# A change to a kernel

A Trainium2 kernel in raw Bass. Each change is traced through the code before it is run; then its result is given, and at the end why.

## The inputs

From the reference program:

~~~python
D_MODEL = 1024
BATCH = 1
SEQ = 512
DEPTH = 1
CHUNK = 64
N_LEFT_CHUNKS = 8
BAND = (N_LEFT_CHUNKS + 1) * CHUNK
ATT_HEADS = 8
ATT_HEAD_DIM = 64
D_ATT = ATT_HEADS * ATT_HEAD_DIM
D_CONV = D_MODEL // 2
CONV_WIDTH = 3
MAX_REL = 128
N_REL = 2 * MAX_REL + 1
EPS = 1e-6
NEG_BIG = -1e30
IN_SIZES = (D_ATT, D_ATT, D_ATT, D_ATT, D_CONV, D_CONV, D_CONV, D_CONV, D_MODEL, D_MODEL)
IN_COLS = sum(IN_SIZES)
IN_SPLITS = tuple(int(s) for s in np.cumsum(IN_SIZES)[:-1])
DEPTH_2 = 2
HEAD_DIM = 128
N_HEADS_A = 4
A_WIDTH = N_HEADS_A * HEAD_DIM
IDX_HEADS = 8
IDX_DIM = 64
IDX_TOPK_MAX = 256
N_HEADS_B = 4
GLA_DK = 64
GLA_DV = 128
GLA_GATE_RANK = 16
GLA_TAU = 16.0
B_WIDTH = N_HEADS_B * GLA_DV
N_HEADS_C = 8
C_WIDTH = N_HEADS_C * HEAD_DIM
SB_QBLOCK = 128
ROPE_THETA = 500000.0
ROPE_FRACTION = 4
D_FF = 4 * D_MODEL
N_EVEN = (DEPTH_2 + 1) // 2
N_ODD = DEPTH_2 // 2
AB_PROJ = sum(AB_SIZES)
_drawn_inputs = setup_inputs
def setup_inputs(seed=0):
    out = dict(first_inputs(seed))
    for name, value in second_inputs(seed + 1).items():
        if name != "x":
            out[name + "_2"] = value
    return out
def setup_inputs(seed=0):
    import zlib
    import numpy as np
    out = dict(_drawn_inputs(seed))
    spreads = {}
    factors = {'rel_bias': 4.642,
     'conv_b': 4.54,
     'gq_a_2': 8.0,
     'gk_a_2': 8.0,
     'b_gate_2': 2.978,
     'g_gla_2': 6.639,
     'gq_c_2': 8.0,
     'gk_c_2': 8.0}
    for name, (base, spread) in spreads.items():
        noise = np.random.default_rng([zlib.crc32(name.encode()), seed]).standard_normal(out[name].shape)
        drawn = base * np.exp(spread * noise) if base else spread * noise
        out[name] = __import__('jax').numpy.asarray(drawn.astype(out[name].dtype))
    for name, factor in factors.items():
        out[name] = (out[name] * factor).astype(out[name].dtype)
    return out
~~~

## The kernel

This version passes the check below. Parts that the changes do not touch are left out, as marked.

~~~python
from contextlib import ExitStack
import numpy as np
import concourse.bass as bass
from concourse import mybir
P = 128
S = 512
D = 1024
KC = D // P
NT = S // P
TW = 256
CH = 64
NCH = S // CH
EPS = 1e-6
NEG = -1e30
INVALID = -3.0e38
TAKEN = -3.4e38
TOPK = 128
F = mybir.dt.float32
R = mybir.dt.float32r
ALU = mybir.AluOpType
# ... lines 21 to 27 stand in the diff
for _n, _i, _nt, _nb in STAGES:
    TILE0[_n], BLOCK0[_n] = _t, _b
    _t += _i * _nt
    _b += _i * _nb
N_TILES = _t + _t % 2
PER = {n: (nt, nb) for n, _, nt, nb in STAGES}
(G_NORM, G_FINAL, G_MIX0, G_FFN0, G_MIX1, G_FFN1) = range(0, 48, 8)
CW0, CW1, CW2, CB = 48, 52, 56, 60
GQA, GKA, GGLA, GQC, GKC, BGATE, NPAR = 64, 65, 66, 67, 68, 69, 71
C_ID, C_P, C_GM, NSMALL = 0, 128, 256, 384
# ... lines 38 to 44 left out
class Step:
    def __init__(self, name, i):
        self.i, (self.nt, self.nb) = i, PER[name]
        self.t0, self.b0 = TILE0[name], BLOCK0[name]
        if isinstance(i, int):
            self.t0, self.b0, self.i = self.t0 + i * self.nt, self.b0 + i * self.nb, None
    def _at(self, base, per):
        return base if self.i is None else self.i * per + base
    def tile(self, k):
        return self._at(self.t0 + k, self.nt)
    def slot(self, k):
        return (self.t0 + k) % 2
    def tile_use(self, k):
        assert self.i is None or self.nt % 2 == 0
        return self._at((self.t0 + k) // 2, self.nt // 2)
    def bank(self, k):
        return (self.b0 + k) % 2
    def block_use(self, k):
        return self._at((self.b0 + k) // 2, self.nb // 2)
class Tally:
    def __init__(self, eng, sem):
        self.eng, self.sem, self.done, self.k, self.i, self.per = eng, sem, 0, 0, None, 0
    def loop(self, i, per):
        self.i, self.per, self.k = i, per, 0
    def end(self, n):
        assert self.k == self.per, (self.k, self.per)
        self.done, self.i, self.k = self.done + n * self.per, None, 0
    def step(self, ins):
        ins.then_inc(self.sem, 1)
        if self.i is None:
            self.done += 1
            self.eng.wait_ge(self.sem, self.done)
# ... lines 77 to 83 stand in the diff
        def sem(name):
            return ctx.enter_context(nc.semaphore(name))
        raw = [sb(f"raw{s}", [P, KC, TW]) for s in range(2)]
        wh = [sb(f"wh{s}", [P, KC, TW], R) for s in range(2)]
        wl = [sb(f"wl{s}", [P, KC, TW], R) for s in range(2)]
        h = sb("h", [P, KC, S])
# ... lines 90 to 93 left out
        mh, ml, oh, ol = ch, cl, nh, nl
        wide = sb("wide", [P, 16, S])
        tmp = sb("tmp", [P, 8, S])
# ... lines 97 to 100 left out
        fb = sb("fb", [P, 2, S])
        extra = sb("extra", [P, 516])
        small = sb("small", [P, NSMALL])
        par = sb("par", [P, NPAR])
        wg = Sb[:, 1024:1280]
# ... lines 106 to 108 left out
        SbB = sb("SbB", [P, 1280])
        PTB = sb("PTB", [P, 1280])
        cols = sb("cols", [P, 48])
        iw = sb("iw", [P, NT, 8])
        top8 = sb("top8", [P, 3, 8])
        ps = {b: ctx.enter_context(nc.psum_tensor(f"ps_{b}", [P, S], F))
              for b in ("G0", "G1", "C0", "C1", "C2", "AV", "ST", "SX")}
        ident = small[:, C_ID:C_ID + P]
        bias = tabs[:].rearrange("p a n -> p (a n)").rearrange("p (h n) -> p h n", h=8)
        nmax, ssum, rsum, eps_c, one_r = cols[:, 0:4], cols[:, 4:8], cols[:, 8:12], cols[:, 12:13], cols[:, 13:14]
        gq_scaled = cols[:, 14:15]
        rt = cols[:, 24:28]
        gain2 = sb("gain2", [P, KC])
# ... lines 122 to 127 stand in the diff
        raw_half = [sem(f"raw_half{s}") for s in range(2)]
        half_hi, half_lo = sem("half_hi"), sem("half_lo")
        w_hi, w_lo = sem("w_hi"), sem("w_lo")
        done = {b: sem(f"done_{b}") for b in ps}
        moved = {b: sem(f"moved_{b}") for b in ps}
        consts_set, dve_set = sem("consts_set"), sem("dve_set")
        pool_step = sem("pool_step")
        dve_step, act_step = sem("dve_step"), sem("act_step")
        tanh_set, v_set = sem("tanh_set"), sem("v_set")
        s_max, s_exp, s_rec, p_ready = sem("s_max"), sem("s_exp"), sem("s_rec"), sem("p_ready")
        cat_lo, y_lo, hid_sq, hid_hi, hid_lo = (sem(n) for n in ("cat_lo", "y_lo", "hid_sq", "hid_hi", "hid_lo"))
        h_final = sem("h_final")
        sq_ready, sq_added, sq_used, acc_set = (sem(n) for n in ("sq_ready", "sq_added", "sq_used", "acc_set"))
        masks_set = sem("masks_set")
        r_set, carried = sem("r_set"), sem("carried")
        st_x, st_y, st_applied = sem("st_x"), sem("st_y"), sem("st_applied")
        n_f, n_hi, n_lo = sem("n_f"), sem("n_hi"), sem("n_lo")
# ... lines 145 to 150 stand in the diff
        stored = sem("stored")
        def passed(eng, sem_, n):
            eng.wait_ge(sem_, n + 1)
        use, count = {}, {}
        def book(bank, key):
            use[key] = (bank, count.get(bank, 0))
            count[bank] = count.get(bank, 0) + 1
# ... lines 158 to 168 left out
        def mix_use(i, bank, n):
            return i * (3 if bank == "AV" else 2) + (n + (bank in ("C0", "C1", "SX")))
# ... lines 171 to 173 left out
        book("SX", ("rt", 0))
        for half in range(2):
            book(f"C{half}", ("v", half))
        for i in range(4):
            for b in MIX[0] + MIX[1]:
                for n in range(3 if b == "AV" else 2):
                    assert b == "ST" or count.get(b, 0) == mix_use(i, b, n)
# ... lines 181 to 189 stand in the diff
                book(f"C{n % 3}", ("idx", n))
            book("C0", ("turnk", p))
            if p == 0:
                for n in range(17, 19):
                    book(f"C{n % 3}", ("idx", n))
            book("C1", ("state", p, 0))
            book("C2", ("state", p, 1))
# ... lines 197 to 225 left out
        def settled(eng, key):
            b, n = use[key]
            passed(eng, moved[b], n + 1)
        def stands(eng, st, k):
            passed(eng, moved[f"G{st.bank(k)}"], st.block_use(k) + 1)
        def ready(eng, key):
            b, n = use[key]
            passed(eng, done[b], n + 1)
        def release(ins, key):
            ins.then_inc(moved[use[key][0]], 1)
        def bank_of(key):
            return ps[use[key][0]]
# ... lines 238 to 249 left out
        GAIN = [par[:, b:b + KC] for b in (G_NORM, G_FINAL)] + [gain2] + [par[:, b:b + KC] for b in (G_FFN0, G_MIX1, G_FFN1)]
        tabA = (tabs[:, 0, :], tabs[:, 1, :])
        tabI = (tabs[:, 2, :], tabs[:, 3, :])
# ... lines 253 to 258 left out
        def _(sp):
            def load(slot, tile):
                sp.dma_start(raw[slot][:].rearrange("p k n -> p (k n)"),
                             wst[tile].rearrange("a p n -> (a p) n") if not isinstance(tile, int)
                             else wst[tile]).then_inc(raw_full[slot], 16)
            def load_half(s, a):
                sem_ = raw_full[s] if a else raw_half[s]
                w = KC * TW // 2
                sp.dma_start(raw[s][:, a * KC // 2:(a + 1) * KC // 2, :].rearrange("p k n -> p (k n)"),
                             wst[s][:, a * w:(a + 1) * w]).then_inc(sem_, 16)
            load_half(0, 0)
            sp.dma_start(par[:], par_d).then_inc(par_in, 16)
            for k in range(KC):
                if k == 2:
                    load_half(0, 1)
                sp.dma_start(h[:, k, :], xT[k * P:(k + 1) * P, :]).then_inc(h_in[k], 16)
            load_half(1, 0)
            load_half(1, 1)
            sp.dma_start(small[:], small_d).then_inc(loaded, 16)
            sp.dma_start(bias, rb_d.rearrange("h p n -> p h n")).then_inc(loaded, 16)
            far = rb_d[:, P - 1:P, 0:1].rearrange("h a b -> (a b) h").to_broadcast([P, 8])
            with nc.allow_non_contiguous_dma(reason="eight words to each partition"):
                sp.dma_start(bfar, far).then_inc(loaded, 16)
            HALF = TILE0["join1"] // 2
            def pair(i):
                for s in range(2):
                    sp.wait_ge(w_lo, i * 2 + (s - 1))
                    load(s, bass.ds(i * 2 + s, 1))
            with sp.Fori(1, HALF + 1) as i:
                pair(i)
# ... lines 289 to 295 stand in the diff
            ready(sp, ("gout", 1, 1))
            sp.dma_start(tabs[:, 0:2, :], tab_d[0:2].rearrange("a p n -> p a n")).then_inc(tables_in, 16)
            sp.dma_start(small[:, C_P:C_P + 2 * P], swap_d).then_inc(tables_in, 16)
            with sp.Fori(GLA_END, N_TILES // 2) as i:
                pair(i)
            for k in range(KC):
                stands(sp, Step("ffn1", 3), 8 + k)
                sp.dma_start(out[k * P:(k + 1) * P, :], h[:, k, :]).then_inc(stored, 16)
            sp.wait_ge(stored, 16 * KC)
        @block.tensor
        def _(pe):
            mm = nc.tensor.matmul
            booked = {}
            def take(key):
                b, n = use[key]
                assert booked.get(b, 0) == n, (key, booked.get(b, 0), n)
                booked[b] = n + 1
                passed(pe, moved[b], n)
# ... lines 314 to 316 left out
            def give_block(ins, st, k):
                ins.then_inc(done[f"G{st.bank(k)}"], 1)
            def need_tile(st, k):
                pe.wait_ge(w_lo, st.tile(k) + 1)
            def three(o, ah, al, bh, bl, first, last):
                mm(o, ah, bh, start=first, stop=False)
                mm(o, ah, bl, start=False, stop=False)
                return mm(o, al, bh, start=False, stop=last)
# ... lines 325 to 354 left out
            def norm_stat(n):
                pe.wait_ge(sq_added, ADD_OF[n] + (2 * KC if n == 2 else KC))
                if n == 2:
                    take(("sum2",))
                    mm(ps["AV"][:], ones[:], acc[1], start=True, stop=True).then_inc(done["AV"], 1)
                    pe.sem_inc(sq_used, 1)
                if n:
                    pe.wait_ge(st_applied, STAT[("norm", n)])
                mm(ps["ST"][:], ones[:], acc[0], start=True, stop=True).then_inc(sq_used, 1)
            def token_scales(n, r, at):
# ... lines 365 to 368 left out
                last.then_inc(done[use[("rt", n)][0]], 1)
            def head_stat(key, after=0):
# ... lines 371 to 373 left out
                mm(ps["ST"][:], ones[:], sq[:, q % 2, :], start=True, stop=True).then_inc(sq_used, 1)
            def last_gla_stat():
# ... lines 376 to 378 left out
                mm(bank_of(("stat",))[:], ones[:], sq[:, q % 2, :], start=True, stop=True).then_inc(sq_used, 1)
                pe.sem_inc(done[use[("stat",)][0]], 1)
            def scores(hd, q, k, rows):
# ... lines 382 to 384 left out
                for t in range(NT):
# ... lines 386 to 391 left out
                    if t:
                        last.then_inc(done[b], 1)
            def turns(hd, need):
                for b in range(3):
                    take(("turn", hd, b))
                for j in range(NT):
# ... lines 398 to 404 left out
                    if j != 2:
                        last.then_inc(done[b], 1)
# ... lines 407 to 427 left out
            for half in range(2):
# ... lines 429 to 441 left out
                ins.then_inc(done[f"C{half}"], 1)
# ... lines 443 to 462 left out
            with pe.Fori(0, 4) as i:
# ... lines 464 to 469 left out
                def sc():
# ... lines 471 to 475 left out
                    for t in range(NT):
                        w = (t + 1) * P
                        for a in range(2):
# ... lines 479 to 481 left out
                            if t:
                                ins.then_inc(done[b], 1)
                def tr(a):
                    for b in MIX[a]:
                        passed(pe, moved[b], mix_use(i, b, 1))
                    for j in range(NT):
# ... lines 488 to 493 left out
                        if j != 2:
                            ins.then_inc(done[b], 1)
                def av():
# ... lines 497 to 504 left out
                    ins.then_inc(done["AV"], 1)
# ... lines 506 to 540 left out
                    pe.wait_ge(n_lo, 8 * LO_OF[n] + c + 1)
                return each
            def perm(r, x):
                take(("perm", r))
                if r < 5:
                    stands(pe, Step("index", 0), r)
                else:
# ... lines 548 to 554 stand in the diff
                if k == 1:
# ... lines 556 to 561 stand in the diff
                take(("idx", n))
                w = (t + 1) * P
                mm(bank_of(("idx", n))[:, 0:w], wide[rows, hh // 2, t * P:(t + 1) * P], wide[rows, 4, 0:w],
                   start=True, stop=True).then_inc(done[use[("idx", n)][0]], 1)
            eb, qe, qm, km, kd = (wide[:, n, :] for n in range(8, 13))
            vg = wide[:, 13:15, :].rearrange("p a n -> p (a n)").rearrange("p (t n) -> p t n", t=NT)
            states = tabs[:].rearrange("p a n -> p (a n)")
            kdt = Sb[:, 0:S]
# ... lines 570 to 585 stand in the diff
                for k in range(6):
# ... lines 587 to 592 stand in the diff
                    if k in (2, 3):
                        project_v(st, k, k // 2, k % 2, each=midway)
                    else:
                        project(st, k, k // 2, (k % 2) * P, mh, ml, each=midway)
                    if p == k == 0:
                        gate_products(p)
                        pe.wait_ge(rope_out, 5)
                    if p and k == 1:
                        head_stat(("gla", 0, 1))
                    if k == 4:
# ... lines 603 to 606 left out
                        last.then_inc(done["C0"], 1)
# ... lines 608 to 610 left out
                    if k == 4:
# ... lines 612 to 614 left out
                        for c in range(NCH - 1):
# ... lines 616 to 622 left out
                            if c in (2, 3, 5, 6):
                                last.then_inc(done[use[key][0]], 1)
                        for a in range(2):
                            key = ("gatt", p, a)
                            rows = slice(64 * a, 64 * a + 64)
                            if a:
                                pe.wait_ge(st_applied, STAT[("gla", 0, 1) if p else ("norm", 1)] + 1)
# ... lines 630 to 633 left out
                            last.then_inc(done[use[key][0]], 1)
# ... lines 635 to 637 left out
                for a in range(2):
# ... lines 639 to 653 left out
                    last.then_inc(done[use[key][0]], 1)
                head_stat(("gla", p, 0))
            def attention_group(name, g, hd, prev, rope, qk0, need, set_sem, set_at, each0=None, ahead=None):
# ... lines 657 to 660 left out
                def block_(k, tile, col):
                    if k % 2 == 0:
                        need_tile(st, tile)
                    if k < 4:
                        project(st, k, tile, col, mh, ml, each=each0 if k == 0 else None)
                    else:
                        project_v(st, k, tile, k % 2)
# ... lines 668 to 674 stand in the diff
                    stands(pe, before, 4)
                    stands(pe, before, 5)
                    for j in range(NT):
                        settled(pe, ("turn", hh, TBANK[j]))
                        last = mm(bank_of(("av", hh))[:, j * P:S], vbuf[:, j, x * P:(x + 1) * P],
                                  MIX_PT[side(hh)][:, TOFF[j]:TOFF[j] + (NT - j) * P], start=j == 0, stop=j == NT - 1)
                    last.then_inc(done[use[("av", hh)][0]], 1)
# ... lines 682 to 692 left out
                if hd is None:
                    so_, standing, mixed = ahead
# ... lines 695 to 699 left out
                    pe.wait_ge(st_applied, STAT[("qk", 7 if name == "dsa" else 23)] + 1)
# ... lines 701 to 798 left out
        def _(act):
            A = nc.scalar.activation
            chain = Tally(act, act_step)
            def split(st, k, kb=None):
                kb = 2 * k if kb is None else kb
                s = st.slot(k + 1)
                act.wait_ge(raw_full[s], st.tile_use(k + 1) * 16 + 16)
                passed(act, done["G1"], st.block_use(kb))
                A(wh[s][:], raw[s][:], ACT.Copy).then_inc(w_hi, 1)
            def ready_block(st, k):
                passed(act, done[f"G{st.bank(k)}"], st.block_use(k) + 1)
                return ps[f"G{st.bank(k)}"]
# ... lines 811 to 827 left out
            def feed(n, c, odd):
# ... lines 829 to 831 left out
                for a in range(2 if n == 2 else 1):
# ... lines 833 to 836 left out
                    A(sq[:, (SQ[("norm", n)] + b) % 2, :], chunk(h, c), ACT.Square,
                      scale=col_at(GAIN[1], c) if a else 1.0).then_inc(sq_ready, 1)
# ... lines 839 to 879 left out
            def normalised(*chunks):
                for c in chunks:
                    act.wait_ge(n_f, c + 1)
                    A(nh[:, c, :], tmp[:, c % 2, :], ACT.Copy).then_inc(n_hi, 1)
            def token_values(j, half, o):
                for a in range(2):
                    t = 2 * half + a
                    ins = A(wide[:, j:j + 4:2, t * P:(t + 1) * P],
                            o[:, a * TW:(a + 1) * TW].rearrange("p (j n) -> p j n", j=2), ACT.Copy,
                            scale=rt[:, t:t + 1])
# ... lines 890 to 892 left out
            for k in range(2):
                token_values(8, k, ready_block(st, k)).then_inc(moved[f"G{k}"], 1)
                normalised(*((0, 1), (2, 3))[k])
            normalised(4, 5)
            for half in range(2):
                ready(act, ("v", half))
                token_values(12, half, ps[f"C{half}"]).then_inc(moved[f"C{half}"], 1)
# ... lines 900 to 903 left out
            A(wh[s2][:], raw[s2][:], ACT.Copy).then_inc(w_hi, 1)
# ... lines 905 to 908 left out
            with act.Fori(0, 2) as i:
                st = Step("gates", i)
                for k in range(4):
                    if k % 2 == 0:
                        split(st, k // 2)
                    tanh_half(wide[:, bass.ds(i * 4 + k, 1), :].rearrange("p a n -> p (a n)"), st, k).then_inc(
                        moved[f"G{st.bank(k)}"], 1)
            with act.Fori(0, 4) as i:
                st = Step("mix1", i)
                def gate(k):
                    tanh_half(wide[:, bass.ds(i * 2 + (8 + k - 6), 1), :].rearrange("p a n -> p (a n)"), st, k).then_inc(
                        moved[f"G{st.bank(k)}"], 1)
                def exponentials(a):
                    for t in range(NT):
                        act.wait_ge(s_max, i * 8 + (4 * a + t + 1))
                        x = MIX_Sb[a][:, OFF[t]:OFF[t] + (t + 1) * P]
                        A(x, x, ACT.Exp, bias=MIX_MAX[a][:, t:t + 1], accum_out=MIX_SUM[a][:, t:t + 1]).then_inc(s_exp, 1)
                def turned(a):
                    for b, (lo, w) in zip(MIX[a], ((0, 512), (512, 384), (896, 384))):
                        passed(act, done[b], mix_use(i, b, 2))
                        A(MIX_PT[a][:, lo:lo + w], ps[b][:, 0:w], ACT.Copy).then_inc(moved[b], 1)
# ... lines 930 to 971 left out
            def values_out(dst, st, k, half):
# ... lines 973 to 976 left out
                last.then_inc(moved[f"G{st.bank(k)}"], 1)
            def index_relu(n):
# ... lines 979 to 981 left out
                if n >= 2:
                    act.wait_ge(idx_acc, n - 1)
                A(sq[:, n % 2, 0:w], bank_of(("idx", n))[:, 0:w], ACT.Relu, scale=0.125).then_inc(
                    moved[use[("idx", n)][0]], 1)
            eb, qe, qm, km, kd = (wide[:, n, :] for n in range(8, 13))
            vg = wide[:, 13:15, :].rearrange("p a n -> p (a n)").rearrange("p (t n) -> p t n", t=NT)
# ... lines 988 to 996 stand in the diff
                chain.step(A(tmp[:, 3, :], tmp[:, 2, :], ACT.Abs))
                chain.step(A(tmp[:, 3, :], tmp[:, 3, :], ACT.Exp, scale=-1.0))
                A(tmp[:, 3, :], tmp[:, 3, :], ACT.Ln, bias=1.0).then_inc(g_log, 1)
                for k in range(6):
                    if p == 0:
                        for n in MIDWAY[k]:
# ... lines 1003 to 1005 left out
                    if k == 1:
                        act.wait_ge(g_scan, 3 * p + 1)
                        A(eb, tmp[:, 3, :], ACT.Exp, scale=1 / 16).then_inc(g_exp, 1)
                        act.wait_ge(g_scan, 3 * p + 2)
                        A(qm, tmp[:, 2, :], ACT.Exp, scale=1 / 16).then_inc(g_exp, 1)
                        A(km, tmp[:, 2, :], ACT.Exp, scale=-1 / 16).then_inc(g_exp, 1)
                        act.wait_ge(g_scan, 3 * p + 3)
                        A(kd, kd, ACT.Exp, scale=1 / 16).then_inc(g_exp, 1)
# ... lines 1014 to 1018 left out
                    elif k == 4:
                        ready(act, ("turnk", p))
                        A(Sb[:, 0:S], ps["C0"][:], ACT.Copy).then_inc(moved["C0"], 1)
# ... lines 1022 to 1025 left out
                        if p:
                            act.wait_ge(st_applied, STAT[("gla", 0, 1)] + 1)
                        stands(act, st, k)
                        A(tmp[:, 5, :], Sb[:, 512:1024], ACT.Tanh, scale=0.5).then_inc(g_silu, 1)
                    elif k == 5:
                        stands(act, st, k)
                        A(tmp[:, 6, :], tmp[:, 4, :], ACT.Tanh, scale=0.5).then_inc(g_silu, 1)
# ... lines 1033 to 1044 left out
            def attention_group(name, g, hd, prev, qk0, soft):
# ... lines 1046 to 1058 left out
                def softplus(hh, banks):
# ... lines 1060 to 1066 left out
                    A(x, x, ACT.Ln, bias=1.0).then_inc(sp_log, 1)
                def exponential(hh, *halves):
                    if not soft:
                        for banks in halves or HALVES:
# ... lines 1071 to 1073 left out
                            A(x, x, ACT.Exp).then_inc(a_ready, 1)
                def turn(hh):
# ... lines 1076 to 1132 left out
            def mlp(name, hid0, key, n):
                def part(i, first=False, last=False):
                    st = Step(name, i)
                    for k in range(8):
# ... lines 1137 to 1141 left out
                        A(oh[:, k, :], tmp[:, k % 2, :], ACT.Square).then_inc(hid_hi, 1)
# ... lines 1143 to 1161 left out
        def _(pool):
            g = nc.gpsimd
            g.memset(ones[:], 1.0).then_inc(consts_set, 1)
            def add_squares(n, c, odd):
                for a in range(2 if n == 2 else 1):
# ... lines 1167 to 1169 left out
                    g.tensor_tensor(acc[a], acc[a], sq[:, (SQ[("norm", n)] + b) % 2, :], ALU.add).then_inc(sq_added, 1)
# ... lines 1171 to 1177 left out
            def normalise(rec_at, a):
                pool.wait_ge(s_rec, rec_at)
                pool.sem_inc(pool_step, 1)
# ... lines 1181 to 1192 left out
            def rope_cos(r, cos, dst):
# ... lines 1194 to 1197 left out
                if r >= 2:
                    pool.wait_ge(rope_out, r - 1)
                g.tensor_tensor(dst, tmp[:, 2 + r % 2, :], cos, ALU.mult).then_inc(rope_c, 1)
            def out_squares(name, n):
                clear(n)
                with pool.Fori(0, 2) as i:
                    for k in range(4):
# ... lines 1205 to 1213 stand in the diff
                pool.wait_ge(w_lo, st.tile(k + 1))
                for c in range(KC):
                    ins = g.tensor_tensor(wl[s][:, c, :], raw[s][:, c, :], wh[s][:, c, :].bitcast(F), ALU.subtract)
                ins.then_inc(w_lo, 1)
            eb, qe, qm, km, kd = (wide[:, n, :] for n in range(8, 13))
            for p in range(2):
# ... lines 1220 to 1224 left out
                pool.wait_ge(g_exp, 4 * p + 2)
                g.tensor_tensor(qm, tmp[:, 0, :], qm, ALU.mult).then_inc(g_prod, 1)
                split(st, 1)
                stands(pool, st, 1)
                pool.wait_ge(g_exp, 4 * p + 3)
                g.tensor_tensor(km, tmp[:, 1, :], km, ALU.mult).then_inc(g_prod, 1)
# ... lines 1231 to 1237 stand in the diff
                        split(Step("dsa", gr), 0)
                    if gr:
                        normalise(7 + 2 * gr + x, side(6 + 2 * gr + x))
                    if gr < 2 and x == 1:
                        split(Step("dsa", gr), 2)
                    for r in (5 + 4 * gr + 2 * x, 6 + 4 * gr + 2 * x) if gr < 2 else ():
# ... lines 1244 to 1265 left out
        def _(dve):
# ... lines 1267 to 1269 left out
            def split(st, k, kb=None):
                s = st.slot(k + 1)
                dve.wait_ge(w_hi, st.tile(k + 1) + 1)
                v.tensor_tensor(wl[s][:], raw[s][:], wh[s][:].bitcast(F), ALU.subtract).then_inc(w_lo, 1)
# ... lines 1274 to 1279 left out
            def ready_block(st, k):
                passed(dve, done[f"G{st.bank(k)}"], st.block_use(k) + 1)
                return ps[f"G{st.bank(k)}"][:]
            def moved_block(ins, st, k):
                ins.then_inc(moved[f"G{st.bank(k)}"], 1)
                stands(dve, st, k)
            def moved_use(ins, key):
                ins.then_inc(moved[use[key][0]], 1)
                settled(dve, key)
            def parts(hi, lo, x, sem_):
                step(v.tensor_copy(hi, x))
                v.tensor_tensor(lo, x, hi.bitcast(F), ALU.subtract).then_inc(sem_, 1)
            stt, ts, tt = v.scalar_tensor_tensor, v.tensor_scalar, v.tensor_tensor
# ... lines 1293 to 1302 left out
            def applied():
                v.tensor_copy(cols[:, 13:14], eps_c).then_inc(st_applied, 1)
# ... lines 1305 to 1324 left out
            for b in ps:
                dve.sem_inc(moved[b], 1)
# ... lines 1327 to 1329 left out
            tt(gain2[:], par[:, G_FINAL:G_FINAL + KC], par[:, G_MIX0:G_MIX0 + KC], ALU.mult).then_inc(dve_set, 1)
            dve.wait_ge(dve_set, 1)
            def first_half(s):
                x = slice(0, KC // 2)
                dve.wait_ge(half_hi, s + 1)
                tt(wl[s][:, x, :], raw[s][:, x, :], wh[s][:, x, :].bitcast(F), ALU.subtract).then_inc(half_lo, 1)
            def second_half(s):
                x = slice(KC // 2, KC)
                dve.wait_ge(w_hi, s + 1)
                tt(wl[s][:, x, :], raw[s][:, x, :], wh[s][:, x, :].bitcast(F), ALU.subtract).then_inc(w_lo, 1)
            def first_sum(c):
# ... lines 1341 to 1343 left out
                tt(acc[0], acc[0] if c > 1 else sq[:, 0, :], sq[:, c % 2, :], ALU.add).then_inc(sq_added, 1)
                if c == 1:
                    dve.wait_ge(sq_added, 1)
                    dve.sem_inc(sq_added, 1)
# ... lines 1348 to 1391 left out
            with dve.Fori(0, 4) as i:
# ... lines 1393 to 1400 left out
                def biased(a):
# ... lines 1402 to 1409 left out
                    stt(out=Sb[:, 128:384], in0=ps[b0][:, 128:384], scalar=0.125, in1=near(0, 256),
                        op0=ALU.mult, op1=ALU.add).then_inc(moved[b0], 1)
                    passed(dve, done[b1], mix_use(i, b1, 1))
                    ts(Sb[:, 384:512], ps[b1][:, 0:128], 0.125, far, ALU.mult, ALU.add)
                    stt(out=Sb[:, 512:768], in0=ps[b1][:, 128:384], scalar=0.125, in1=near(0, 256),
                        op0=ALU.mult, op1=ALU.add).then_inc(moved[b1], 1)
                    passed(dve, done[b2], mix_use(i, b2, 1))
                    ts(Sb[:, 768:1024], ps[b2][:, 0:256], 0.125, far, ALU.mult, ALU.add)
                    stt(out=Sb[:, 1024:1280], in0=ps[b2][:, 256:512], scalar=0.125, in1=near(0, 256),
                        op0=ALU.mult, op1=ALU.add).then_inc(moved[b2], 1)
# ... lines 1420 to 1442 left out
                tt(dyn(cl, 4), fb[:, 1, :], dyn(ch, 4).bitcast(F), ALU.subtract).then_inc(cat_lo, 1)
# ... lines 1444 to 1449 left out
                dve.sem_inc(moved["AV"], 1)
            chain.end(4)
            with dve.Fori(0, 2) as i:
                st = Step("join1", i)
                chain.loop(i, 8)
                for t in range(2):
                    for c in range(2):
# ... lines 1457 to 1462 left out
                        stt(out=fb[:, 0, :], in0=at(wide, 8), scalar=1.0, in1=ready_block(st, k),
                            op0=ALU.add, op1=ALU.mult).then_inc(moved[f"G{st.bank(k)}"], 1)
# ... lines 1465 to 1496 left out
            step(v.memset(extra[:, 0:S:CH], 0.0))
            idx = wide[:, 5:8, :].rearrange("p a n -> p (a n)")[:, 0:1280]
            def rope_add(r, sin, cos_part, dst):
                ready(dve, ("perm", r))
                moved_use(tt(tmp[:, 4, :], ps["SX"][:], sin, ALU.mult), ("perm", r))
                dve.wait_ge(rope_c, r + 1)
# ... lines 1503 to 1512 stand in the diff
                    ready(dve, ("sum2",))
                    dve.wait_ge(sq_used, STAT[("norm", 1)] + 1)
                    step(ts(tmp[:, 4, :], ps["ST"][:], EPS / D, EPS * EPS, ALU.mult, ALU.add))
                    stt(out=tmp[:, 7, :], in0=ps["AV"][:], scalar=1.0 / D, in1=tmp[:, 4, :], op0=ALU.mult,
                        op1=ALU.add).then_inc(st_x, 1)
                    newton(("norm", 2), r2).then_inc(r_set, 1)
                    dve.wait_ge(r_set, 2)
                    step(ts(eps_row, tmp[:, 7, :], EPS, None, ALU.mult))
# ... lines 1521 to 1544 stand in the diff
                settled(dve, ("idx", n))
                acc = idx[:, OFF[t]:OFF[t] + w]
                wcol = iw[:, t, hh:hh + 1]
                if hh == 0:
                    ins = ts(acc, sq[:, n % 2, 0:w], wcol, None, ALU.mult)
                else:
                    ins = stt(out=acc, in0=sq[:, n % 2, 0:w], scalar=wcol, in1=acc, op0=ALU.mult, op1=ALU.add)
# ... lines 1552 to 1572 left out
            def head_out(p, a, meanwhile=lambda: None):
                key = ("gout", p, a)
                y = rsqrt(("gla", p, a), P, meanwhile=meanwhile)
                if p and a:
                    dve.sem_inc(moved[use[("stat",)][0]], 1)
                moved_use(stt(out=fb[:, 0, :], in0=bank_of(key)[:], scalar=par[:, GGLA:GGLA + 1], in1=y,
                              op0=ALU.mult, op1=ALU.mult), key)
                dve.sem_inc(st_applied, 1)
# ... lines 1581 to 1583 left out
            for p in range(2):
# ... lines 1585 to 1588 left out
                v.tensor_tensor_scan(tmp[:, 3, :], extra[:, 0:S], tmp[:, 2, :], 0.0, ALU.mult, ALU.add).then_inc(g_scan, 1)
                dve.wait_ge(g_scan, 3 * p + 1)
                tt(tmp[:, 2, :].rearrange("p (c t) -> p c t", t=CH), cum,
                   cum[:, :, 31:32].to_broadcast([P, NCH, CH]), ALU.subtract).then_inc(g_scan, 1)
# ... lines 1593 to 1649 left out
            def attention_group(name, g, hd, prev, rope, qk0, soft):
                st = Step(name, g)
                def apply(n):
                    y = rsqrt(("qk", qk0 + n), P, eps_row if soft else far_eps,
                              lambda: choose(0, 1, 1))
                    if soft:
                        gain = par[:, GKA:GKA + 1] if n % 2 else par[:, GQA:GQA + 1]
                        dst, sem_ = tmp[:, 2 + (rope + n) % 2, :], rope_x
                    else:
                        gain = par[:, GKC:GKC + 1] if n % 2 else gq_scaled
                        dst, sem_ = wide[:, 8 + n, :], x_set
                    stands(dve, st, n)
                    stt(out=dst, in0=tmp[:, n % 2, :], scalar=gain, in1=y, op0=ALU.mult, op1=ALU.mult).then_inc(sem_, 1)
# ... lines 1663 to 1707 left out
                if hd is None:
# ... lines 1709 to 1712 left out
                    if soft:
                        dve.wait_ge(w_lo, TILE0["outab"] + 1)
# ... lines 1715 to 1724 left out
                if not soft and g == 0:
                    mean_square(("norm", 4), D).then_inc(st_x, 1)
# ... lines 1727 to 1731 left out
                    moved_use(v.tensor_copy(rt, ps["AV"][:, 0:4]), ("rt", 4))
# ... lines 1733 to 1752 left out
                else:
                    split(st, 2)
                    apply(2)
                    apply(3)
                if soft and g == 0:
                    assert taken[1:] == [TOPK // 8] * 3
# ... lines 1759 to 1765 stand in the diff
                attention_group("dsa", g, 8 + 2 * g, 6 + 2 * g if g else None, 5 + 4 * g, 4 * g, True)
            attention_group("dsa", 2, None, 10, 0, 0, True)
            residual("outab", 3)
            def mlp(name, hid0, key, n):
                def part(i, first=False, last=False):
                    st = Step(name, i)
                    for k in range(8):
# ... lines 1773 to 1780 left out
                        tt(ol[:, k, :], tmp[:, 2 + k % 2, :], oh[:, k, :].bitcast(F), ALU.subtract).then_inc(hid_lo, 1)
# ... lines 1782 to 1805 left out
def weight_stream(x):
    w, parts = x["w_in"][0], []
    Q, K, V, ZA, GB, GC, U, ZC, GA, GG = (512 * n for n in (0, 1, 2, 3, 4, 5, 6, 7, 8, 10))
    parts += [w[:, V:V + 512], w[:, ZA:ZA + 512], w[:, GA:GA + D]]
    for j in range(4):
        o = P * j
        parts.append(blocks(w, Q + o, K + o, GC + o, U + o, GB + o, ZC + o, GG + 2 * o, GG + 2 * o + P))
    parts.append(np.concatenate([x["w_att_out"][0], x["w_conv_out"][0]], 0))
    parts.append(x["w_out"][0])
# ... lines 1815 to 1824 stand in the diff
    def heads(w, q, k, v, n):
        for a in range(0, n, 2):
            o = P * a
            parts.append(blocks(w, q + o, k + o, q + o + P, k + o + P, v + o, v + o + P))
    def mlp(up, down):
        for g in range(4):
# ... lines 1831 to 1849 left out
    return np.ascontiguousarray(np.concatenate([c(a) for a in cols], 1))
def rotary(head):
# ... lines 1852 to 1855 left out
    cos, sin, swap = np.ones((P, S), np.float32), np.zeros((P, S), np.float32), np.zeros((P, P), np.float32)
# ... lines 1857 to 1863 left out
def constants():
    small = np.zeros((P, NSMALL), np.float32)
    ca, sa, pa = rotary(128)
    ci, si, pi = rotary(64)
    i, j = np.arange(P)[:, None], np.arange(P)[None, :]
    small[:, C_ID:C_ID + P] = np.eye(P)
# ... lines 1870 to 1886 stand in the diff
            for n, a in arrays.items()]
    out = nc.dram_tensor("outT", (D, S), F, kind="ExternalOutput").ap()
    build(nc, *args, out)
    r = run_bass_kernel_spmd(nc, [arrays], core_ids=[0])
    return np.ascontiguousarray(r.results[0]["outT"].T)[None]
~~~

## The check

Each version is built for the chip and then run in the instruction-level simulator with its race detector on. The run must end, and the outputs must be finite and agree with the reference within bounds. A version can fail by a data race, a semaphore race, a deadlock, NaN or inf, wrong values, a read of memory that it has not written, or a refusal by the build. The simulator fills memory that was never written with NaN and refuses most reads of bytes that still belong to an earlier tile.

## Change 1, to the kernel above

~~~diff
--- before.py
+++ after.py
@@ -21,7 +21,7 @@
 ACT = mybir.ActivationFunctionType
 AX = mybir.AxisListType.X
 STAGES = [("values", 1, 4, 6), ("gates", 2, 2, 4), ("mix1", 4, 4, 8), ("join1", 2, 2, 8), ("out1", 2, 2, 4),
-          ("index", 1, 3, 6), ("gla", 2, 3, 6), ("dsa", 2, 3, 6), ("outab", 2, 2, 4),
+          ("index", 1, 3, 4), ("gla", 2, 3, 6), ("dsa", 2, 3, 6), ("outab", 2, 2, 4),
           ("ffn0", 4, 8, 16), ("stick", 4, 3, 6), ("outc", 2, 2, 4), ("ffn1", 4, 8, 16)]
 TILE0, BLOCK0 = {}, {}
 _t = _b = 0
@@ -77,7 +77,7 @@
         else:
             self.k += 1
             self.eng.wait_ge(self.sem, self.i * self.per + (self.done + self.k))
-def build(nc, xT, wst, par_d, wg_d, rb_d, small_d, swap_d, tab_d, out):
+def build(nc, xT, wst, par_d, wg_d, rb_d, small_d, swap_d, tab_d, turn_d, out):
     with ExitStack() as ctx:
         def sb(name, shape, dt=F):
             return ctx.enter_context(nc.sbuf_tensor(name, shape, dt))
@@ -122,6 +122,12 @@
         acc = [fb[:, n, :] for n in range(2)]
         far_eps, eps_row = wide[:, 7, :], SbB[:, 0:S]
         bfar = cols[:, 16:24]
+        IK, GL, IW, IZ = 0, 64, 80, 88
+        keys = fb[:, 0, :].rearrange("p (t d n) -> p t d n", t=NT, d=2)
+        low_gate = PTB[:, 512:576].rearrange("p (t n) -> p t n", t=NT)
+        turn_cos = SbB[:, 512:640].rearrange("p (t d n) -> p t d n", t=NT, d=2)
+        turn_sin = SbB[:, 640:768].rearrange("p (t d n) -> p t d n", t=NT, d=2)
+        turned_by = [SbB[:, a:a + 128].rearrange("p (t d n) -> p t d n", t=NT, d=2) for a in (768, 896)]
         loaded, par_in = sem("loaded"), sem("par_in")
         h_in = [sem(f"h_in{k}") for k in range(KC)]
         raw_full = [sem(f"raw_full{s}") for s in range(2)]
@@ -145,6 +151,7 @@
         tables_in = sem("tables_in")
         rope_x, rope_c, rope_out, x_set = sem("rope_x"), sem("rope_c"), sem("rope_out"), sem("x_set")
         idx_acc = sem("idx_acc")
+        key_raw, key_set = sem("key_raw"), sem("key_set")
         g_log, g_scan, g_exp, g_prod, g_silu = (sem(n) for n in ("g_log", "g_scan", "g_exp", "g_prod", "g_silu"))
         sp_log, a_ready = sem("sp_log"), sem("a_ready")
         ob_lo = sem("ob_lo")
@@ -181,9 +188,11 @@
                     book(b, ("mix", i, b, n))
         book("AV", ("sum2",))
         book("AV", ("rt", 2))
-        for r in range(5):
+        for r in range(4):
             book("SX", ("perm", r))
-        book("SX", ("iw",))
+        book("C2", ("mixed",))
+        book("SX", ("keys",))
+        book("AV", ("gate_in",))
         for p in range(2):
             book("SX", ("gate", p))
             for n in (range(17) if p == 0 else ()):
@@ -289,7 +298,9 @@
             sp.wait_ge(s_max, 32)
             sp.dma_start(tabs[:], tab_d.rearrange("a p n -> p a n")).then_inc(tables_in, 16)
             passed(sp, done["C2"], mix_use(4, "C2", 0))
-            sp.dma_start(wg[32:48, :], wg_d).then_inc(tables_in, 16)
+            sp.dma_start(wg[0:16, :], wg_d).then_inc(tables_in, 16)
+            passed(sp, done["AV"], mix_use(4, "AV", 0))
+            sp.dma_start(SbB[:, 512:768], turn_d).then_inc(tables_in, 16)
             GLA_END = (TILE0["dsa"] + 1) // 2 + 1
             with sp.Fori(HALF + 1, GLA_END) as i:
                 pair(i)
@@ -548,7 +559,7 @@
                     pe.wait_ge(rope_x, r - 4)
                 mm(ps["SX"][:], small[:, C_P:C_P + P], x, start=True, stop=True).then_inc(done["SX"], 1)
             st = Step("index", 0)
-            for k in range(6):
+            for k in range(4):
                 if k % 2 == 0:
                     need_tile(st, k // 2)
                 project(st, k, k // 2, (k % 2) * P, mh, ml, each=fed_by(2) if k == 0 else None)
@@ -556,6 +567,29 @@
                     token_scales(2, fb[:, 1, :], 2)
                 if k:
                     perm(k - 1, tmp[:, 2 + (k - 1) % 2, :])
+            need_tile(st, 2)
+            take(("mixed",))
+            o, s = bank_of(("mixed",)), st.slot(2)
+            for t in range(NT):
+                x = slice(t * P, (t + 1) * P)
+                for c in range(KC):
+                    ins = three(o[:, t * IZ:(t + 1) * IZ], mh[:, c, x], ml[:, c, x], wh[s][:, c, 0:IZ],
+                                wl[s][:, c, 0:IZ], c == 0, c == KC - 1)
+            ins.then_inc(done[use[("mixed",)][0]], 1)
+            perm(3, tmp[:, 3, :])
+            def key_turns(c):
+                if c != KC // 2:
+                    return
+                take(("keys",))
+                pe.wait_ge(key_set, 1)
+                for t in range(NT):
+                    ins = nc.tensor.transpose(ps["SX"][:, t * P:(t + 1) * P],
+                                              fb[:, 0, t * P:(t + 1) * P], ident)
+                ins.then_inc(done["SX"], 1)
+                take(("gate_in",))
+                for t in range(NT):
+                    ins = nc.tensor.transpose(ps["AV"][0:16, t * P:(t + 1) * P], low_gate[:, t, :], ident)
+                ins.then_inc(done["AV"], 1)
             def index_score(n):
                 t, hh = IDX[n]
                 rows = slice(64 * (hh % 2), 64 * (hh % 2) + 64)
@@ -570,16 +604,10 @@
             for p in range(2):
                 st = Step("gla", p)
                 def gate_products(p):
-                    stands(pe, Step("index", 0), 5)
                     if p == 0:
-                        take(("iw",))
-                        for t in range(NT):
-                            last = nc.tensor.transpose(ps["SX"][:, t * 8:t * 8 + 8],
-                                                       wide[0:8, 15, t * P:(t + 1) * P], ident[0:8, 0:8])
-                        last.then_inc(done["SX"], 1)
+                        settled(pe, ("gate_in",))
                     take(("gate", p))
-                    pe.wait_ge(tables_in, 32)
-                    mm(ps["SX"][:], wg[32:48, p * P:(p + 1) * P], wide[32:48, 15, :],
+                    mm(ps["SX"][:], wg[0:16, p * P:(p + 1) * P], wide[0:16, 15, :],
                        start=True, stop=True).then_inc(done["SX"], 1)
                 if p:
                     gate_products(p)
@@ -587,6 +615,8 @@
                     if k % 2 == 0:
                         need_tile(st, k // 2)
                     def midway(c):
+                        if p == k == 0:
+                            key_turns(c)
                         if p == 0 and k and c == (KC if k in (2, 3) else KC // 2):
                             for n in MIDWAY[k]:
                                 index_score(n)
@@ -668,7 +698,7 @@
                 def turn_perm(k):
                     if rope:
                         if k == g == 0:
-                            pe.wait_ge(tables_in, 64)
+                            pe.wait_ge(tables_in, 80)
                         perm(rope + k, tmp[:, 2 + (rope + k) % 2, :])
                 def do_av(x, hh):
                     take(("av", hh))
@@ -988,9 +1018,22 @@
             for p in range(2):
                 st = Step("gla", p)
                 if p == 0:
+                    ready(act, ("mixed",))
+                    settled(act, ("rt", 2))
+                    o = bank_of(("mixed",))
+                    for t in range(NT):
+                        z = t * IZ
+                        A(keys[:, t], o[:, z + IK:z + IK + 64].rearrange("p (d n) -> p d n", d=1).to_broadcast([P, 2, 64]),
+                          ACT.Copy, scale=rt[:, t:t + 1]).then_inc(key_raw, 1)
+                    for t in range(NT):
+                        z = t * IZ
+                        A(low_gate[:, t, :], o[:, z + GL:z + GL + 16], ACT.Copy, scale=rt[:, t:t + 1]).then_inc(key_raw, 1)
                     act.wait_ge(rope_out, 5)
-                if p == 0:
                     split(st, 0)
+                    ready(act, ("keys",))
+                    A(wide[:, 4, :], ps["SX"][:], ACT.Copy).then_inc(moved["SX"], 1)
+                    ready(act, ("gate_in",))
+                    A(wide[0:16, 15, :], ps["AV"][0:16, :], ACT.Copy).then_inc(moved["AV"], 1)
                 ready(act, ("gate", p))
                 A(tmp[:, 2, :], ps["SX"][:], ACT.Identity, bias=par[:, BGATE + p:BGATE + p + 1]).then_inc(moved["SX"], 1)
                 settled(act, ("gate", p))
@@ -1205,9 +1248,10 @@
                         add_squares(n, i * 4 + k, k % 2)
             pool.wait_ge(y_lo, 8)
             out_squares("out1", 2)
-            pool.wait_ge(tables_in, 32)
-            for r in range(5):
+            pool.wait_ge(tables_in, 48)
+            for r in range(4):
                 rope_cos(r, tabI[0], tmp[:, r % 2, :])
+            pool.sem_inc(rope_c, 1)
             def split(st, k):
                 s = st.slot(k + 1)
                 pool.wait_ge(w_hi, st.tile(k + 1) + 1)
@@ -1231,7 +1275,7 @@
                 pool.wait_ge(g_exp, 4 * p + 4)
                 g.tensor_tensor(kd, tmp[:, 1, :], kd, ALU.mult).then_inc(g_prod, 1)
                 split(st, 2)
-            pool.wait_ge(tables_in, 64)
+            pool.wait_ge(tables_in, 80)
             for gr in range(3):
                 for x in range(2):
                     if gr < 2 and x == 0:
@@ -1503,10 +1547,10 @@
                 ins = tt(dst, tmp[:, 4, :], cos_part, ALU.add)
                 ins.then_inc(rope_out, 1)
                 dve.wait_ge(rope_out, r + 1)
-            dve.wait_ge(tables_in, 32)
+            dve.wait_ge(tables_in, 48)
             st = Step("index", 0)
             r2 = fb[:, 1, :]
-            for k in range(6):
+            for k in range(4):
                 if k % 2 == 0:
                     split(st, k // 2)
                 if k == 0:
@@ -1521,24 +1565,40 @@
                     dve.sem_inc(moved["AV"], 1)
                     dve.sem_inc(st_applied, 1)
                     mean_square(("norm", 1), D).then_inc(st_x, 1)
-                dst = tmp[:, 2 + k % 2, :] if k < 5 else wide[:, 15, :]
-                moved_block(tt(dst, ready_block(st, k), r2, ALU.mult), st, k)
+                moved_block(tt(tmp[:, 2 + k % 2, :], ready_block(st, k), r2, ALU.mult), st, k)
                 if k == 0:
                     step(newton(("norm", 1), tmp[:, 5, :]))
                 if k == 1:
                     ready(dve, ("rt", 2))
                     moved_use(v.tensor_copy(rt, ps["AV"][:, 0:4]), ("rt", 2))
-                for c in ((), (), (0, 1), (2, 3), (4, 5), (6, 7))[k]:
+                for c in ((), (), (0, 1, 2), (3, 4, 5))[k]:
                     last = stt(out=h[:, c, :], in0=h[:, c, :], scalar=par[:, G_FINAL + c:G_FINAL + c + 1],
                                in1=tmp[:, 5, :], op0=ALU.mult, op1=ALU.mult)
                 if k >= 2:
                     step(last)
-                if k == 5:
-                    applied()
                 if k:
                     rope_add(k - 1, tabI[1], tmp[:, (k - 1) % 2, :], wide[:, k - 1, :])
-            ready(dve, ("iw",))
-            moved_use(ts(iw[:].rearrange("p t n -> p (t n)"), ps["SX"][:, 0:32], 8 ** -0.5, None, ALU.mult), ("iw",))
+            split(st, 2)
+            for c in (6, 7):
+                last = stt(out=h[:, c, :], in0=h[:, c, :], scalar=par[:, G_FINAL + c:G_FINAL + c + 1],
+                           in1=tmp[:, 5, :], op0=ALU.mult, op1=ALU.mult)
+            step(last)
+            applied()
+            rope_add(3, tabI[1], tmp[:, 1, :], wide[:, 3, :])
+            dve.sem_inc(rope_out, 1)
+            ready(dve, ("mixed",))
+            mixed = bank_of(("mixed",))
+            for t in range(NT):
+                z = t * IZ + IW
+                last = ts(iw[:, t, :], mixed[:, z:z + 8], rt[:, t:t + 1], 8 ** -0.5, ALU.mult, ALU.mult)
+            step(last)
+            dve.wait_ge(key_raw, 8)
+            dve.sem_inc(moved[use[("mixed",)][0]], 1)
+            by_cos, by_sin = turned_by
+            tt(by_cos, keys[:, :, :, 0:16], turn_cos, ALU.mult)
+            tt(by_sin[:, :, :, 0:8], keys[:, :, :, 8:16], turn_sin[:, :, :, 0:8], ALU.mult)
+            step(tt(by_sin[:, :, :, 8:16], keys[:, :, :, 0:8], turn_sin[:, :, :, 8:16], ALU.mult))
+            tt(keys[:, :, :, 0:16], by_cos, by_sin, ALU.add).then_inc(key_set, 1)
             def index_add(n):
                 t, hh = IDX[n]
                 w = (t + 1) * P
@@ -1759,7 +1819,7 @@
                     step(ts(idx[:, P:1280], idx[:, P:1280], -3.2e38, NEG, ALU.is_gt, ALU.mult))
                 if prev is not None:
                     output(prev + 1)
-            dve.wait_ge(tables_in, 64)
+            dve.wait_ge(tables_in, 80)
             step(v.tensor_copy(ident_r[:], ident))
             v.tensor_copy(mask_r[:], small[:, C_SN:C_SN + P]).then_inc(masks_set, 1)
             for g in range(2):
@@ -1815,10 +1875,8 @@
     w = x["w_in_ab_2"][0]
     QA, KA, VA, IQ = 0, 512, 1024, 1536
     IK, IW, QB, KB, VB, GL, OG = 2048, 2112, 2120, 2376, 2632, 3144, 3160
-    z = np.zeros((D, P), w.dtype)
-    z[:, 0:8] = w[:, IW:IW + 8]
-    z[:, 32:48] = w[:, GL:GL + 16]
-    parts += [w[:, IQ:IQ + 512], w[:, IK:IK + 64], w[:, IK:IK + 64], z]
+    parts += [w[:, IQ:IQ + 512], w[:, IK:IK + 64], w[:, GL:GL + 16], w[:, IW:IW + 8],
+              np.zeros((D, 2 * P - 88), w.dtype)]
     for p in range(2):
         parts.append(blocks(w, QB + P * p, KB + P * p, VB + 2 * P * p, VB + 2 * P * p + P,
                             OG + 2 * P * p, OG + 2 * P * p + P))
@@ -1870,17 +1928,21 @@
     small[:, C_P:C_P + P] = pi
     small[:, C_GM:C_GM + P] = (i <= j) & (i // CH == j // CH)
     earlier = np.where(j < i, 0.0, NEG).astype(np.float32)
-    return small, np.concatenate([pa, earlier], 1), np.stack([ca, sa, ci, si])
+    def by_token(a):
+        return a.T.reshape(NT, P, 1, 16).repeat(2, 2).transpose(1, 0, 2, 3).reshape(P, 8 * 16)
+    sign = np.repeat(np.array([-1.0, 1.0], np.float32), 8)[:, None]
+    turn = np.concatenate([by_token(ci[0:16]), by_token(sign * si[0:16])], 1)
+    return small, np.concatenate([pa, earlier], 1), np.stack([ca, sa, ci, si]), np.ascontiguousarray(turn)
 def kernel(**inputs):
     import concourse.bacc as bacc
     from concourse.bass_utils import run_bass_kernel_spmd
     x = {k: np.asarray(a) for k, a in inputs.items()}
-    small, swap, tables = constants()
+    small, swap, tables, turn = constants()
     near = np.minimum(P + np.arange(P)[:, None] - np.arange(2 * P)[None, :], P) + P
     arrays = {
         "xT": np.ascontiguousarray(x["x"][0].T), "wst": weight_stream(x), "par_d": parameters(x),
         "wg_d": np.ascontiguousarray(x["w_gate_up_2"][0]), "rb_d": np.ascontiguousarray(x["rel_bias"][0][:, near]),
-        "small_d": small, "swap_d": swap, "tab_d": tables,
+        "small_d": small, "swap_d": swap, "tab_d": tables, "turn_d": turn,
     }
     nc = bacc.Bacc("TRN2", target_bir_lowering=False, num_devices=1, dynamic_dma_scratch_size=1024)
     args = [nc.dram_tensor(n, a.shape, mybir.dt.from_np(a.dtype), kind="ExternalInput").ap()
~~~

### Trace

1. Hunks in order.
- STAGES: index drops from 6 to 4 blocks and keeps 3 tiles.
- `build`: new `turn_d`; new views on fb[:,0], PTB[512:576], SbB[512:1024]; semaphores `key_raw`, `key_set`.
- Booking: four perms; `mixed` on C2, `keys` on SX, `gate_in` on AV; `iw` gone.
- SP: wg moves to partitions 0:16; a third DMA fills SbB[512:768]. Totals become 48, then 80.
- PE: four index blocks, mixed matmuls, transposes, new gate operands.
- ACT: eight scaled copies out of C2, then the keys and gate copies.
- Pool: four `rope_cos`, then a bare `pool.sem_inc(rope_c, 1)`.
- DVE: four blocks, the tail, `iw` from C2, the key rotation.
- Host: weight columns and the turn table.

2. Are the host layouts consistent? The new tile holds IK 64, GL 16, IW 8 and 168 zeros, so 256 columns. With the 512 IQ columns that is 768, equal to three tiles of 256. IK=0, GL=64, IW=80, IZ=88 match. `by_token` goes 512x16, (4,128,1,16), (4,128,2,16), (128,4,2,16), then [128,128]. Two of these give 256 columns, the width of SbB[512:768]. The sign vector gives x0·cos − x8·sin in the first half. Whether `rotary` keeps its sign in sin or in swap is in left-out lines.

3. Does the tile without G blocks break slot reuse? BLOCK0 stays even after the change. DVE's `split(st, 2)` fills gla tile 0, in the slot of index tile 1, whose blocks 2 and 3 precede it; ACT's index splits are left out. ACT's gla `split(st, 0)` fills gla tile 1, in the slot of the mixed tile. Its G1 wait does not cover the mixed matmuls, but `ready(act, ("mixed",))` comes first. Pool's `wl` write waits on `w_hi`, so it follows too.

4. Mixed matmuls: t=3 ends at column 4·88=352, inside one 512-word bank. The groups run one after another. By the PSUM page, a later group's first matmul clears only bits, so finished data of t=0 survives t=1. C2 has 8 mix uses, then `mixed` as use 8, then idx uses. PE takes them in that order.

5. Is the table data ordered before use? All three early DMAs must land for 48; the last two are issued after `gout`, so 48 cannot be met by them, and 80 is all five. PE dropped its own wait before reading wg. It now has `settled(pe, ("gate_in",))`: ACT increments AV after `rope_out` 5, and DVE reached that after `tables_in` 48. That chain covers wg and wide[0:16,15]. The SbB load waits for 12 AV uses, after the mix transposes. Unseen join1 or out1 use of SbB cannot be judged.

6. Key path. ACT makes four key copies and four gate copies, key_raw=8. DVE waits 8, multiplies, and sets key_set=1; PE waits `key_set` before both transpose sets. The key transposes give 128 partitions, two copies of 64, which ACT puts in wide[:,4]. The gate transposes give [16,128] pieces. PE takes `gate` on SX only after ACT's keys move, so the index scores find wide[:,4] written. No cycle: `rope_out` 5 comes from DVE without needing gla block 0, and of the gla tiles PE's key turn needs only gla tile 0, prepared by the index splits.

7. DVE loop: k=0 and k=1 touch no h chunk; k=2 takes 0,1,2; k=3 takes 3,4,5; the tail takes 6,7. The ropes are 0 at k=1, 1 at k=2, 2 at k=3, and 3 in the tail. For r=3 the cosine part is tmp[:,1], matching Pool's `tmp[:, r % 2, :]`. `dve.sem_inc(rope_out, 1)` follows `dve.wait_ge(rope_out, 4)` inside `rope_add`, so it makes exactly 5.

8. Is Pool's matching increment equally guarded? The last trip issues `g.tensor_tensor(dst, tmp[:, 3, :], cos, ALU.mult).then_inc(rope_c, 1)`, and next comes `pool.sem_inc(rope_c, 1)`. No wait stands between them. With three ropes complete, rope_c is 3. The PSUM page of the Trainium skill says semaphore operations are sequencer instructions and can fire once prior instructions are dispatched, before they complete. So the bare increment can make 4 while the fourth product is still being written.
DVE's `dve.wait_ge(rope_c, r + 1)` with r=3 asks for exactly 4, then reads tmp[:,1]. Two different increments can meet that wait. The code elsewhere places `dve.wait_ge(sq_added, 1)` before `dve.sem_inc(sq_added, 1)`, the shape missing here. In time, perm 3 sits behind 96 mixed matmuls, so the product would normally be long finished; stale values are unlikely, but the order is not established.

9. Who reads C2 after `mixed`? ACT: `ready(act, ("mixed",))`, then eight copies out of `o`. DVE: `ready(dve, ("mixed",))`, then four `ts(iw[:, t, :], mixed[:, z:z + 8], ...)`. `dve.wait_ge(key_raw, 8)` comes only after those four reads, and ACT waits for nothing from them. The two streams are unordered on one bank and the same 128 partitions. The same page says ScalarE reads with VectorE reads in one bank and quadrant raise a collision even at disjoint columns. ACT starts when mixed is done; DVE comes after perm 3 and two 512-wide operations, roughly 1.5 us later, while eight ACTIVATEs of at least 186 ns are still about in progress. An overlap is plausible, and nothing forbids it.

10. Remaining operands: fp32 transposes use the fp32 identity; the K=16 matmul starts both sides at partition 0; GpSimd touches no PSUM; the PSUM broadcast is an input only. `by_cos` is written before a stepped later DVE operation, so the stepped wait covers it in queue order. iw scaling by rt and 8^-0.5 replaces the former r2 product, so values agree.

11. Weighing. Layouts, counts and bookings close. Two orderings stay open: the unguarded `rope_c` increment and the unordered ACT and DVE reads of C2. Numbers would probably come out right on the likely schedule, so the outcome hangs on the detector. The `rope_c` wait is met first by DVE and fits a wait that different increments can meet; the C2 bank conflict ranks second. The forecast is a semaphore race, with some chance that neither is reported.

Verdict before the run: it fails with a semaphore race (chance of passing: 36 in 100).

### Result

The version failed with a semaphore race.

~~~text
SemaphoreRace: DVE (I-9958) waits for semaphore $166 rope_c >= 3, which can be met by Pool (I-8843) (incremented it to 3) and also by Pool (I-8847) (incremented it to 5): on hardware the wait may pass after either.
~~~

## Trying a fix

Step 8 found this unguarded increment. I-8847, to 5, is the bare `pool.sem_inc(rope_c, 1)`; I-8843, to 3, is the product for r=2. The message names DVE's wait for 3, one rope earlier than the wait for 4 traced there; one wait for all four products covers both.

~~~diff
--- before.py
+++ after.py
@@ -1252,4 +1252,5 @@
             for r in range(4):
                 rope_cos(r, tabI[0], tmp[:, r % 2, :])
+            pool.wait_ge(rope_c, 4)
             pool.sem_inc(rope_c, 1)
             def split(st, k):
~~~

The bare increment now follows all four products, so it comes after every increment that DVE's waits for 1 to 4 count. The total stays 5, and dsa still starts at 6. No cycle is visible: the fourth product asks only for `rope_out` 2 and its input, neither of which needs the fifth count. The two unordered readers of C2 from step 9, and faults in left-out lines, remain the risk. Chance of passing: 77 in 100.

The patched version failed with a data race.

~~~text
PsumBankConflict: PSUM bank conflict (core 0): DVE READ(ps_C2) and the earlier Activation READ(ps_C2) both use PSUM bank 4, partitions 0-31, and nothing orders them: the earlier instruction is Activation instruction #199 and engine DVE is only synchronized with Activation instructions through #191. Two engines may not access one 2048-byte PSUM bank within the same 32-partition quadrant at the same time, reads included and whether or not their bytes overlap (here partitions 0-127 on Activation and 0-127 on DVE): the bank is one single-ported RAM per partition and the hardware does not arbitrate. On trn2 the NEFF runs to completion and NRT reports TRAINIUM_NC_ERROR_TYPE_PSUM_COLLISION (NRT_EXEC_COMPLETED_WITH_ERR, code 1004), a colliding read can return corrupted data and a colliding Activation or DVE write is mostly dropped; measured for every pairing of a PE write, an Activation read or write and a DVE read or write in one block, clean across quadrants and across banks. Order the two with a semaphore wait, or put them on different banks. (neuron-cc's scheduler fences such pairs, in a
~~~

### A second try, on top of the first

The first fault is gone and another, which it hid, now shows. The printed part of the message, cut at its end, gives bank 4 to `ps_C2`: DVE reads it with Activation instruction #199 unordered, being synchronized only through #191. The gap of eight likely is ACT's eight copies out of `mixed`. DVE passes `ready(dve, ("mixed",))` and issues its four `ts` reads for `iw`; only afterwards does it reach `dve.wait_ge(key_raw, 8)`. Change 1 added both readers, as step 9 noted. The repair can put all eight copies before the first `ts`. Moving the existing wait up does so with no new count. The release of the bank still follows both readers, through `step(last)` for DVE. The `keys` and `gate_in` banks are read by ACT alone.

~~~diff
--- before.py
+++ after.py
@@ -1589,4 +1589,5 @@
             dve.sem_inc(rope_out, 1)
             ready(dve, ("mixed",))
+            dve.wait_ge(key_raw, 8)
             mixed = bank_of(("mixed",))
             for t in range(NT):
@@ -1594,5 +1595,4 @@
                 last = ts(iw[:, t, :], mixed[:, z:z + 8], rt[:, t:t + 1], 8 ** -0.5, ALU.mult, ALU.mult)
             step(last)
-            dve.wait_ge(key_raw, 8)
             dve.sem_inc(moved[use[("mixed",)][0]], 1)
             by_cos, by_sin = turned_by
~~~

The eighth `key_raw` increment ends ACT's reads of C2, and DVE's four reads now follow it. ACT's copies need only the mixed matmuls and `rt`, both settled without this part of DVE's stream, so no cycle forms. ACT's later index reads of C2 wait for PE, which waits for the release. No count changes. Later faults in the gla stage or the left-out lines, hidden until now, are the remaining risk. Chance of passing: 79 in 100.

The patched version passed the check.

The run confirms both waits together; each fault is cured by real order, though the patched version was not run on a chip. "The `keys` and `gate_in` banks are read by ACT alone" holds for those two uses; DVE reads SX in `rope_add` and AV for `rt`. That ACT's index reads wait for PE rests on left-out lines.

## Why change 1 failed

The printed waits before product r=3 reach only `rope_out` 2, which proves two products complete, so product r=2 may still be writing tmp[:, 0] when the bare increment lands. Here the uncounted increment would be safe only after the wait or after the counted increments; by the PSUM skill page dispatch gives neither. Before the change a fifth real product made the last increment. By that page a chip can be harmed too: DVE may add a stale tmp[:, 0].

For C2 the rule is that page's as well: two engines may not access one bank and quadrant at once, reads included. Waiting for the same matmuls orders neither reader against the other. Before the change `iw` came from SX, in a use that DVE alone read. On a chip a collision can return wrong data and end with status 1004.

The trace in hindsight. Steps 8 and 9 decided it, and both findings hold. Step 8 was too narrow: it began from "With three ropes complete" and examined only the wait for 4, while the printed waits prove two complete. Step 9's conflict was hidden until the first try closed the race. Step 11 ranked the two in the order in which the runs reported them.

The counts of 768 columns, 96 matmuls and 12 AV uses recount correctly. Step 9's 1.5 us was a guess, and the order it found missing did not depend on it. Steps 2, 3 and 5 left `rotary`, ACT's index splits and SbB's users to omitted lines; the patched version passed with them unchanged.

To carry over. When a bare semaphore increment replaces a removed instruction's increment to keep a count, check it against every wait on that semaphore that does not count it: order it after that wait, or after the increments that the wait counts. A wait on the engine for its own earlier increments, as here, is one way to get that order. Check every consumer threshold above the proven count, not only the last. When two engines access one PSUM bank in the same 32-partition quadrant, reads included, order them against each other, not only after the writer, or put them on different banks.
